# A change to a kernel

A Trainium2 kernel in Tile. Each change is traced through the code before it is run; then its result is given, and at the end why.

## The reference

~~~python
import math
import jax, jax.numpy as jnp
from jax import lax
import numpy as np
D_MODEL = 1024
BATCH = 1
SEQ = 512
DEPTH = 1
RET_HEADS = 4
RET_DK = 64
RET_DV = 128
RET_QK = RET_HEADS * RET_DK
RET_V = RET_HEADS * RET_DV
CHUNK = 128
FOX_HEADS = 8
FOX_DH = 64
FOX_W = FOX_HEADS * FOX_DH
Q_BLOCK = 128
D_FF = -(-8 * D_MODEL // (3 * 256)) * 256
ROPE_BASE = 10000.0
EPS = 1e-6
IN_SIZES = (RET_QK, RET_QK, RET_V, RET_V, FOX_W, FOX_W, FOX_W, FOX_HEADS, D_MODEL, D_MODEL)
IN_COLS = sum(IN_SIZES)
kernel_name = "hybrid_retention_fox_gated_block"
def rmsnorm(x, g):
    xf = x.astype(jnp.float32)
    y = xf * lax.rsqrt(jnp.mean(xf * xf, axis=-1, keepdims=True) + EPS)
    return (y * g.astype(jnp.float32)).astype(x.dtype)
def rotary(x, pos):
    half = x.shape[-1] // 2
    inv_freq = 1.0 / (ROPE_BASE ** (jnp.arange(half, dtype=jnp.float32) / half))
    ang = pos[:, None] * inv_freq[None, :]
    cos = jnp.cos(ang)[None, :, None, :]
    sin = jnp.sin(ang)[None, :, None, :]
    xf = x.astype(jnp.float32)
    x1, x2 = xf[..., :half], xf[..., half:]
    return jnp.concatenate([x1 * cos - x2 * sin, x1 * sin + x2 * cos], axis=-1)
def retention_chunkwise(q, k, v):
    B, S, H, dk = q.shape
    dv = v.shape[-1]
    n = S // CHUNK
    log_g = jnp.log1p(-(2.0 ** (-5.0 - jnp.arange(H, dtype=jnp.float32))))
    qc = q.astype(jnp.float32).reshape(B, n, CHUNK, H, dk)
    kc = k.astype(jnp.float32).reshape(B, n, CHUNK, H, dk)
    vc = v.astype(jnp.float32).reshape(B, n, CHUNK, H, dv)
    idx = jnp.arange(CHUNK, dtype=jnp.float32)
    diff = idx[:, None] - idx[None, :]
    decay = jnp.where(diff[None] >= 0, jnp.exp(jnp.maximum(diff, 0.0)[None] * log_g[:, None, None]), 0.0)
    scores = jnp.einsum('bnihd,bnjhd->bnhij', qc, kc) * decay[None, None]
    intra = jnp.einsum('bnhij,bnjhe->bnihe', scores, vc)
    zeta = jnp.exp((CHUNK - 1.0 - idx)[None, :] * log_g[:, None])
    chunk_kv = jnp.einsum('bnjhd,hj,bnjhe->bnhde', kc, zeta, vc)
    g_chunk = jnp.exp(CHUNK * log_g)[:, None, None]
    def step(r_prev, kv):
        return g_chunk * r_prev + kv, r_prev
    r0 = jnp.zeros((B, H, dk, dv), jnp.float32)
    _, states = lax.scan(step, r0, jnp.moveaxis(chunk_kv, 1, 0))
    states = jnp.moveaxis(states, 0, 1)
    xi = jnp.exp((idx + 1.0)[None, :] * log_g[:, None]).T
    inter = jnp.einsum('bnihd,bnhde->bnihe', qc, states) * xi[None, None, :, :, None]
    return (intra + inter).reshape(B, S, H, dv)
def forgetting_attention(q, k, v, log_f):
    B, S, H, d = q.shape
    nb = S // Q_BLOCK
    scale = 1.0 / math.sqrt(d)
    c = jnp.cumsum(log_f, axis=1).transpose(0, 2, 1)
    qh = q.transpose(0, 2, 1, 3)
    kh = k.transpose(0, 2, 1, 3)
    vh = v.transpose(0, 2, 1, 3)
    qb = qh.reshape(B, H, nb, Q_BLOCK, d).transpose(2, 0, 1, 3, 4)
    cb = c.reshape(B, H, nb, Q_BLOCK).transpose(2, 0, 1, 3)
    pos_k = jnp.arange(S)
    def block(args):
        i, q_blk, c_blk = args
        s = jnp.einsum('bhqd,bhkd->bhqk', q_blk, kh).astype(jnp.float32) * scale
        s = s + c_blk[..., None] - c[:, :, None, :]
        pos_q = i * Q_BLOCK + jnp.arange(Q_BLOCK)
        mask = pos_k[None, :] <= pos_q[:, None]
        s = jnp.where(mask[None, None], s, -jnp.inf)
        p = jax.nn.softmax(s, axis=-1)
        return jnp.einsum('bhqk,bhkd->bhqd', p.astype(vh.dtype), vh)
    out = lax.map(block, (jnp.arange(nb), qb, cb))
    return out.transpose(1, 2, 0, 3, 4).reshape(B, H, S, d).transpose(0, 2, 1, 3)
def split_cols(z):
    offs = np.cumsum(np.array(IN_SIZES))[:-1].tolist()
    return jnp.split(z, offs, axis=-1)
def setup_inputs(seed: int = 0) -> dict:
    key = jax.random.key(seed)
    ks = jax.random.split(key, 16)
    f32 = jnp.float32
    nrm = lambda k, shp: jax.random.normal(k, shp, f32)
    L = DEPTH
    return {
        "x": nrm(ks[0], (BATCH, SEQ, D_MODEL)),
        "g_mix": 1.0 + 0.02 * nrm(ks[1], (L, D_MODEL)),
        "w_in": nrm(ks[2], (L, D_MODEL, IN_COLS)) * D_MODEL ** -0.5,
        "b_forget": 1.0 + 0.5 * nrm(ks[3], (L, FOX_HEADS)),
        "g_ret_norm": 1.0 + 0.02 * nrm(ks[4], (L, RET_V)),
        "w_ret_o": nrm(ks[5], (L, RET_V, D_MODEL)) * RET_V ** -0.5,
        "g_fox_q": 1.0 + 0.02 * nrm(ks[6], (L, FOX_DH)),
        "g_fox_k": 1.0 + 0.02 * nrm(ks[7], (L, FOX_DH)),
        "w_fox_o": nrm(ks[8], (L, FOX_W, D_MODEL)) * FOX_W ** -0.5,
        "w_out": nrm(ks[9], (L, D_MODEL, D_MODEL)) * D_MODEL ** -0.5,
        "g_ffn": 1.0 + 0.02 * nrm(ks[10], (L, D_MODEL)),
        "w_gate": nrm(ks[11], (L, D_MODEL, D_FF)) * D_MODEL ** -0.5,
        "w_up": nrm(ks[12], (L, D_MODEL, D_FF)) * D_MODEL ** -0.5,
        "w_down": nrm(ks[13], (L, D_FF, D_MODEL)) * D_FF ** -0.5,
    }
def reference(x, g_mix, w_in, b_forget, g_ret_norm, w_ret_o, g_fox_q, g_fox_k, w_fox_o,
              w_out, g_ffn, w_gate, w_up, w_down):
    B, S, _ = x.shape
    pos = jnp.arange(S, dtype=jnp.float32)
    for l in range(DEPTH):
        h = rmsnorm(x, g_mix[l])
        z = h @ w_in[l]
        q_r, k_r, v_r, gt_r, q_f, k_f, v_f, f_f, a_r, a_f = split_cols(z)
        q_r = rotary(q_r.reshape(B, S, RET_HEADS, RET_DK), pos)
        k_r = rotary(k_r.reshape(B, S, RET_HEADS, RET_DK), pos) * (RET_DK ** -0.5)
        v_r = v_r.reshape(B, S, RET_HEADS, RET_DV)
        o_r = retention_chunkwise(q_r, k_r, v_r)
        mu = jnp.mean(o_r, axis=-1, keepdims=True)
        var = jnp.mean(jnp.square(o_r - mu), axis=-1, keepdims=True)
        o_r = ((o_r - mu) * lax.rsqrt(var + EPS)).reshape(B, S, RET_V) * g_ret_norm[l].astype(jnp.float32)
        o_r = (jax.nn.silu(gt_r.astype(jnp.float32)) * o_r).astype(x.dtype)
        y_r = o_r @ w_ret_o[l]
        q_f = rmsnorm(q_f.reshape(B, S, FOX_HEADS, FOX_DH), g_fox_q[l])
        k_f = rmsnorm(k_f.reshape(B, S, FOX_HEADS, FOX_DH), g_fox_k[l])
        v_f = v_f.reshape(B, S, FOX_HEADS, FOX_DH)
        log_f = jax.nn.log_sigmoid(f_f.astype(jnp.float32) + b_forget[l].astype(jnp.float32))
        o_f = forgetting_attention(q_f, k_f, v_f, log_f).reshape(B, S, FOX_W).astype(x.dtype)
        y_f = o_f @ w_fox_o[l]
        merged = (jax.nn.sigmoid(a_r.astype(jnp.float32)) * y_r.astype(jnp.float32)
                  + jax.nn.sigmoid(a_f.astype(jnp.float32)) * y_f.astype(jnp.float32)).astype(x.dtype)
        x = x + merged @ w_out[l]
        h2 = rmsnorm(x, g_ffn[l])
        ff = (jax.nn.silu(h2 @ w_gate[l]) * (h2 @ w_up[l])) @ w_down[l]
        x = x + ff
    return x
_drawn_inputs = setup_inputs
def setup_inputs(seed=0):
    import zlib
    import numpy as np
    out = dict(_drawn_inputs(seed))
    spreads = {}
    factors = {'g_mix': 3.226, 'g_ret_norm': 8.0, 'g_fox_q': 8.0, 'g_fox_k': 8.0, 'g_ffn': 11.645}
    for name, (base, spread) in spreads.items():
        noise = np.random.default_rng([zlib.crc32(name.encode()), seed]).standard_normal(out[name].shape)
        drawn = base * np.exp(spread * noise) if base else spread * noise
        out[name] = __import__('jax').numpy.asarray(drawn.astype(out[name].dtype))
    for name, factor in factors.items():
        out[name] = (out[name] * factor).astype(out[name].dtype)
    return out
~~~

## The kernel

This version passes the check below. Lines that stand in the diff are not repeated here, as marked.

~~~python
import math
from contextlib import ExitStack
import numpy as np
import concourse.bass as bass
import concourse.tile as tile
from concourse import mybir
from concourse._compat import with_exitstack
F32 = mybir.dt.float32
F32R = mybir.dt.float32r
I32 = mybir.dt.int32
BF16 = mybir.dt.bfloat16
AF = mybir.ActivationFunctionType
ALU = mybir.AluOpType
AX = mybir.AxisListType
P = 128
D = 1024
S = 512
NT = S // P
# ... lines 19 to 25 stand in the diff
NEG = -1e30
C_ID = 0
C_GMIX = C_ID + P
C_GFFN = C_GMIX + NK
# ... lines 30 to 37 stand in the diff
C_EARLY = C_MASK + P
C_COS = 0
# ... lines 40 to 48 stand in the diff
    act, mm = nc.scalar.activation, nc.tensor.matmul
    def f32(ap):
        return ap.bitcast(F32)
    cst = tc.alloc_tile_pool(name="cst", bufs=1, side="left")
    wp = tc.alloc_tile_pool(name="wp", bufs=1, side="left")
# ... lines 54 to 59 stand in the diff
    ps = tc.alloc_tile_pool(name="ps", bufs=2, space=PS)
    def bank(tag):
        return ps.tile([P, 512], F32, name=tag, tag=tag, bufs=2)
    ce = cst.tile([P, C_EARLY], F32, name="ce")
    nc.scalar.dma_start(out=ce, in_=c_early)
    ident = ce[:, C_ID:C_ID + P]
    def rsqrt(dst, ss, inv_n, shape, nm):
        v = sm.tile(shape, F32, name=nm + "v", tag=nm + "v")
        yi = sm.tile(shape, I32, name=nm + "y", tag=nm + "y")
        a = sm.tile(shape, F32, name=nm + "a", tag=nm + "a")
        y = yi.bitcast(F32)
        ts(out=v, in0=ss, scalar1=inv_n, scalar2=EPS, op0=ALU.mult, op1=ALU.add)
        ts(out=yi, in0=v.bitcast(I32), scalar1=1, scalar2=None, op0=ALU.logical_shift_right)
        ts(out=yi, in0=yi, scalar1=-1.0, scalar2=float(0x5F3759DF), op0=ALU.mult, op1=ALU.add)
        for i in range(3):
            stt(out=a, in0=y, scalar=-0.5, in1=y, op0=ALU.mult, op1=ALU.mult)
            tt(out=a, in0=a, in1=v, op=ALU.mult)
# ... lines 77 to 88 stand in the diff
        else:
            w = width // len(gain)
            for i, g in enumerate(gain):
                sl = slice(i * w, (i + 1) * w)
                act(out=h[:, sl], in_=raw[:, sl], func=AF.Copy, scale=g)
                stt(out=l[:, sl], in0=raw[:, sl], scalar=g, in1=f32(h)[:, sl], op0=ALU.mult, op1=ALU.subtract)
        return h, l
    def split_w(src, width=1024, gain=None):
        return split_raw(load_w(src, width), width, gain)
    def gmix(k):
        return ce[:, C_GMIX + k:C_GMIX + k + 1]
    def gffn(k):
        return ce[:, C_GFFN + k:C_GFFN + k + 1]
    def three(o, sh, sl, mh, ml, first, last):
        mm(o, lhsT=sh, rhs=mh, start=first, stop=False)
        mm(o, lhsT=sh, rhs=ml, start=False, stop=False)
        mm(o, lhsT=sl, rhs=mh, start=False, stop=last)
    def split_ps(src, h, l):
        nc.scalar.copy(out=h, in_=src)
        tt(out=l, in0=src, in1=f32(h), op=ALU.subtract)
    xh = hp.tile([P, NK, S], F32R, name="xh")
    xl = hp.tile([P, NK, S], F32R, name="xl")
    ss1 = cst.tile([P, NT], F32, name="ss1")
    rstd1 = cst.tile([P, NT], F32, name="rstd1")
    xts = [rtok.tile([P, 2, D], F32, name="xt", tag=f"rtok{t2}") for t2 in range(2)]
    xts = [xts[t // 2][:, t % 2, :] for t in range(NT)]
    def load_x(t):
        nc.sync.dma_start(out=xts[t], in_=x[t * P:(t + 1) * P, :])
    def turn_x(t):
        for half in range(2):
            pt = bank(("tp", "sc")[half])
            for j in range(4):
                k = half * 4 + j
                nc.tensor.transpose(out=pt[:, j * P:(j + 1) * P], in_=xts[t][:, k * P:(k + 1) * P], identity=ident)
            ptv = pt.rearrange("p (j q) -> p j q", j=4)
            split_ps(ptv, xh[:, half * 4:half * 4 + 4, t * P:(t + 1) * P], xl[:, half * 4:half * 4 + 4, t * P:(t + 1) * P])
    def stat_x(t):
        junk = ftok.tile([P, D], BF16, name="junk", tag="sq", bufs=1)
        act(out=junk, in_=xts[t], func=AF.Square, accum_out=ss1[:, t:t + 1])
        rsqrt(rstd1[:, t:t + 1], ss1[:, t:t + 1], 1.0 / D, [P, 1], "n1")
    load_x(0)
    raws = [load_w(w_tok[2, u]) for u in range(2)]
    load_x(1)
    raws += [load_w(w_tok[2, 2])]
    load_x(2)
    load_x(3)
    turn_x(0)
    first_units = [split_raw(r, 1024, [gmix(2 * u), gmix(2 * u + 1)]) for u, r in enumerate(raws)]
    first_units.append(split_w(w_tok[2, 3], 1024, [gmix(6), gmix(7)]))
    stat_x(0)
    for t in range(1, NT):
        turn_x(t)
# ... lines 141 to 155 stand in the diff
        for t in range(NT):
            rb = sm.tile([P, P], F32, name="rb", tag="rb")
            ts(out=rb, in0=ones, scalar1=r[:, t:t + 1], scalar2=None, op0=ALU.mult)
            nc.tensor.transpose(out=pb[:, t * P:(t + 1) * P], in_=rb, identity=ident)
        nc.scalar.copy(out=dst, in_=pb)
    def tok_group(src, evac, cuts=((0, 512),), us=None):
        width = 2 * cuts[-1][1]
        if us is None:
            us = [split_w(src[u], width, [gmix(2 * u), gmix(2 * u + 1)]) for u in range(4)]
        us = [(h[:, :width].rearrange("p (k c) -> p k c", k=2), l[:, :width].rearrange("p (k c) -> p k c", k=2)) for h, l in us]
        for t in range(NT):
            tq = slice(t * P, (t + 1) * P)
            accs = []
            for a, b in cuts:
                acc = bank("acc")
                for k in range(NK):
                    h, l = us[k // 2]
                    three(acc[:, :b - a], xh[:, k, tq], xl[:, k, tq], h[:, k % 2, a:b], l[:, k % 2, a:b], k == 0, k == NK - 1)
                accs.append(acc)
            evac(t, accs)
    def evac_to(dst, func):
        def f(t, accs):
            act(out=dst[:, t, :], in_=accs[0], func=func, scale=rstd1[:, t:t + 1])
        return f
    rz = rtok.tile([P, NT, 512], F32, name="rz", tag="rz")
    vr = rtok.tile([P, NT, 512], F32, name="vr", tag="rtok0")
    gs = rtok.tile([P, NT, 512], F32, name="gs", tag="rtok1")
    tok_group(None, evac_to(rz, AF.Copy), us=first_units)
    tok_group(w_tok[3], evac_to(vr, AF.Copy))
    tok_group(w_tok[4], evac_to(gs, AF.Silu))
    orh = orp.tile([P, RH, S], F32R, name="orh")
    orl = orp.tile([P, RH, S], F32R, name="orl")
# ... lines 188 to 194 stand in the diff
        z5 = rz[:, t, :].rearrange("p (a h s d) -> p a h s d", a=2, h=RH, s=2)
        z1, z2 = z5[:, :, :, 0, :], z5[:, :, :, 1, :]
        c = cosv[:, t].broadcast_to([P, 2, RH, 32])
        s = sinv[:, t].broadcast_to([P, 2, RH, 32])
        rot = rwk.tile([P, 512], F32, name="rot", tag="rot")
        r5 = rot.rearrange("p (a h s d) -> p a h s d", a=2, h=RH, s=2)
        ta = rwk.tile([P, 2, RH, 32], F32, name="ta", tag="ta", bufs=1)
        tb = rwk.tile([P, 2, RH, 32], F32, name="tb", tag="tb", bufs=1)
        gp.tensor_tensor(out=ta, in0=z1, in1=c, op=ALU.mult)
        gp.tensor_tensor(out=tb, in0=z2, in1=s, op=ALU.mult)
        gp.tensor_tensor(out=r5[:, :, :, 0, :], in0=ta, in1=tb, op=ALU.subtract)
        td = rwk.tile([P, 2, RH, 32], F32, name="td", tag="ta", bufs=1)
        tcc = rwk.tile([P, 2, RH, 32], F32, name="tcc", tag="tb", bufs=1)
# ... lines 208 to 228 stand in the diff
            rows = slice(e * 64, (e + 1) * 64)
            sp = bank("sc")
            for a in range(2):
                mm(sp[:, a * P:(a + 1) * P], lhsT=rT[rows, 2 + a, :], rhs=rT[rows, a, :], start=True, stop=True)
            tt(out=sT[:, e * 256:(e + 1) * 256], in0=sp[:, 0:256], in1=dec[:, e * 256:(e + 1) * 256], op=ALU.mult)
            o[e] = bank("av")
            for a in range(2):
                h = 2 * a + e
                os = slice(a * P, (a + 1) * P)
                mm(o[e][:, os], lhsT=sT[:, (2 * e + a) * P:(2 * e + a + 1) * P], rhs=vr[:, t, h * P:(h + 1) * P], start=True, stop=t == 0)
                if t:
                    mm(o[e][:, os], lhsT=rT[rows, 4 + a, :], rhs=st[rows, a, :], start=False, stop=True)
        o = [o[h % 2][:, (h // 2) * P:(h // 2 + 1) * P] for h in range(RH)]
        if t < NT - 1:
            kv = bank("tp")
            for h in range(RH):
                rows = slice((h % 2) * 64, (h % 2 + 1) * 64)
                mm(kv[rows, (h // 2) * P:(h // 2 + 1) * P], lhsT=kz[:, h * RDK:(h + 1) * RDK], rhs=vr[:, t, h * P:(h + 1) * P], start=True, stop=True)
            sn = rwk.tile([P, 2, P], F32, name="sn", tag="sn")
            if t == 0:
                nc.vector.tensor_copy(out=sn, in_=kv[:, 0:256].rearrange("p (a e) -> p a e", a=2))
            else:
                for a in range(2):
                    stt(out=sn[:, a, :], in0=st[:, a, :], scalar=ce[:, C_GCH + a:C_GCH + a + 1], in1=kv[:, a * P:(a + 1) * P], op0=ALU.mult, op1=ALU.add)
            st = sn
        mv = sm.tile([P, RH, 2], F32, name="mv", tag="mv")
        bs = sm.tile([P, RH, 6], F32, name="bs", tag="bs")
        r4 = sm.tile([P, RH], F32, name="r4", tag="r4")
        for h in range(RH):
            nc.vector.bn_stats(out=bs[:, h, :], in_=o[h])
            nc.vector.bn_aggr(out=mv[:, h, :], in_=bs[:, h, :])
        rsqrt(r4, mv[:, :, 1], 1.0, [P, RH], "n4")
        og = rwk.tile([P, 512], F32, name="og", tag="og", bufs=1)
        for h in range(RH):
            hs = slice(h * P, (h + 1) * P)
            ts(out=og[:, hs], in0=o[h], scalar1=mv[:, h, 0:1], scalar2=r4[:, h:h + 1], op0=ALU.subtract, op1=ALU.mult)
        tt(out=og, in0=og, in1=gs[:, t, :], op=ALU.mult)
        pt = bank("tp")
        for h in range(RH):
            nc.tensor.transpose(out=pt[:, h * P:(h + 1) * P], in_=og[:, h * P:(h + 1) * P], identity=ident)
# ... lines 269 to 284 stand in the diff
    lff = lf.rearrange("p t h -> p (t h)")
    stt(out=fa, in0=fzf, scalar=-1.0, in1=fzf, op0=ALU.mult, op1=ALU.max)
    act(out=fa, in_=fa, func=AF.Exp, scale=-1.0)
    act(out=fa, in_=fa, func=AF.Ln, bias=1.0)
    stt(out=lff, in0=fzf, scalar=0.0, in1=fa, op0=ALU.min, op1=ALU.subtract)
    cps = bank("tp")
    for t in range(NT):
# ... lines 292 to 367 stand in the diff
            hv, lv = (v[:, :1024].rearrange("p (k c) -> p k c", k=4) for v in (h, l))
            for k in range(4):
                fs = slice(m2 * P, (m2 + 1) * P)
                three(acc, hv[:, k, fs], lv[:, k, fs], mh[:, kk, :], ml[:, kk, :], kk == 0, kk == nk - 1)
                kk += 1
    sig = {}
    def gates(mp):
        for g in range(2):
            us = [split_w(w_a[g, mp, u], 1024, [gmix(4 * u + i) for i in range(4)]) for u in range(2)]
# ... lines 377 to 394 stand in the diff
        for m2 in range(2):
            m = 2 * mp + m2
            ar = bank("sc")
            feat(ur, orh, orl, 4, m2, ar)
            af = bank("av")
            feat(uf, ofh, ofl, 4, m2, af)
            s0, s1 = sig[0, m], sig[1, m]
            act(out=s0, in_=s0, func=AF.Sigmoid)
            act(out=s1, in_=s1, func=AF.Sigmoid)
            tt(out=s0, in0=ar, in1=s0, op=ALU.mult)
            tt(out=s1, in0=af, in1=s1, op=ALU.mult)
            tt(out=s0, in0=s0, in1=s1, op=ALU.add)
            nc.scalar.copy(out=mgh[:, m, :], in_=s0)
            tt(out=mgl[:, m, :], in0=s0, in1=f32(mgh)[:, m, :], op=ALU.subtract)
    sgp.release()
    ofp.release()
    orp.release()
    xp = tc.alloc_tile_pool(name="xp", bufs=1, side="right")
    xgh = xp.tile([P, NK, S], F32R, name="xgh")
    xgl = xp.tile([P, NK, S], F32R, name="xgl")
    x1 = xp.tile([P, NT, D], F32, name="x1")
    r2 = xp.tile([P, S], F32, name="r2")
    ss2 = xp.tile([P, NT], F32, name="ss2")
    rstd2 = xp.tile([P, NT], F32, name="rstd2")
    for mp in range(4):
        us = [split_w(w_o[mp, u]) for u in range(2)]
        for m2 in range(2):
            m = 2 * mp + m2
            acc = bank(("acc", "av")[m2])
            feat(us, mgh, mgl, NK, m2, acc)
            xn = xp.tile([P, S], F32, name="xn", tag="xn", bufs=2)
            tt(out=xn, in0=acc, in1=f32(xl)[:, m, :], op=ALU.add)
            tt(out=xn, in0=xn, in1=f32(xh)[:, m, :], op=ALU.add)
            act(out=xgh[:, m, :], in_=xn, func=AF.Copy, scale=gffn(m))
            stt(out=xgl[:, m, :], in0=xn, scalar=gffn(m), in1=f32(xgh)[:, m, :], op0=ALU.mult, op1=ALU.subtract)
            pt = bank("tp")
            for t in range(NT):
                nc.tensor.transpose(out=pt[:, t * P:(t + 1) * P], in_=xn[:, t * P:(t + 1) * P], identity=ident)
            nc.scalar.copy(out=x1[:, :, m * P:(m + 1) * P], in_=pt.rearrange("p (t f) -> p t f", t=NT))
    for t in range(NT):
        junk = xp.tile([P, D], BF16, name="junk2", tag="junk2", bufs=1)
        act(out=junk, in_=x1[:, t, :], func=AF.Square, accum_out=ss2[:, t:t + 1])
    rsqrt(rstd2, ss2, 1.0 / D, [P, NT], "n2")
    broadcast_cols(rstd2, r2)
    mgp.release()
    hp.release()
    fp = tc.alloc_tile_pool(name="fp", bufs=1, side="left")
    pf = fp.tile([P, NF, S], F32, name="pf")
    turn = 0
    for fp2 in range(NF // 2):
        gts = []
        us = [split_w(w_gu[0, fp2, u]) for u in range(2)]
        for m2 in range(2):
            acc = bank(("acc", "sc", "av")[turn % 3])
            turn += 1
            feat(us, xgh, xgl, NK, m2, acc)
            gt = fp.tile([P, S], F32, name="gt", tag="fa", bufs=5)
            tt(out=gt, in0=acc, in1=r2, op=ALU.mult)
            act(out=gt, in_=gt, func=AF.Silu)
            gts.append(gt)
        us = [split_w(w_gu[1, fp2, u]) for u in range(2)]
        for m2 in range(2):
            acc = bank(("acc", "sc", "av")[turn % 3])
            turn += 1
            feat(us, xgh, xgl, NK, m2, acc)
            up = fp.tile([P, S], F32, name="up", tag="fb", bufs=5)
            tt(out=up, in0=acc, in1=r2, op=ALU.mult)
            nc.gpsimd.tensor_tensor(out=pf[:, 2 * fp2 + m2, :], in0=up, in1=gts[m2], op=ALU.mult)
    accs = [bank(("tp", "acc", "sc", "av")[b // 2]) for b in range(8)]
    TAIL = 4
    parts = []
    def down(k, b):
        t, c = b // 2, b % 2
        h, l, ph, pl = parts[k]
        three(accs[b], ph[:, t * P:(t + 1) * P], pl[:, t * P:(t + 1) * P], h[:, c * 512:(c + 1) * 512], l[:, c * 512:(c + 1) * 512], k == 0, k == NF - 1)
    for k in range(NF):
        h, l = split_w(w_dn[k])
        ph = fp.tile([P, S], F32R, name="ph", tag="fa", bufs=5)
        pl = fp.tile([P, S], F32R, name="pl", tag="fb", bufs=5)
        nc.scalar.copy(out=ph, in_=pf[:, k, :])
        tt(out=pl, in0=pf[:, k, :], in1=f32(ph), op=ALU.subtract)
        parts.append((h, l, ph, pl))
        if k < NF - TAIL:
            for b in range(8):
                down(k, b)
    for b in range(8):
        for k in range(NF - TAIL, NF):
            down(k, b)
        t, c = b // 2, b % 2
        cs = slice(c * 512, (c + 1) * 512)
        ot = fp.tile([P, 512], F32, name="ot", tag="fa", bufs=5)
        tt(out=ot, in0=accs[b], in1=x1[:, t, cs], op=ALU.add)
        nc.sync.dma_start(out=out[t * P:(t + 1) * P, cs], in_=ot)
# ... lines 488 to 493 stand in the diff
    f = np.float32
    half = RDK // 2
    inv = (f(1.0) / (f(10000.0) ** (np.arange(half, dtype=f) / f(half)))).astype(f)
    ang = (np.arange(S, dtype=f)[:, None] * inv[None, :]).astype(f).astype(np.float64)
    lg = np.log1p(-(2.0 ** (-5.0 - np.arange(RH)))).astype(f)
    idx = np.arange(P, dtype=f)
    ex = lambda a: np.exp(a.astype(f).astype(np.float64)).astype(f)
    def rope(a):
        a = a.astype(f).reshape(NT, P, half).transpose(1, 0, 2)
# ... lines 503 to 509 stand in the diff
    tri = np.triu(np.ones((P, P), f))
    mask = np.where(idx[None, :] <= idx[:, None], 0, NEG).astype(f)
    return {
        "ident": np.eye(P, dtype=f), "xi": xi, "zeta": zeta, "gch": gchp, "tri": tri, "mask": mask,
        "cos": rope(np.cos(ang)), "sin": rope(np.sin(ang)), "dec": np.concatenate([dec[0], dec[2], dec[1], dec[3]], 1),
    }
_CONST = _constants()
_OUTS = [((S, D), "float32")]
# ... lines 518 to 541 stand in the diff
        "w_gu": np.stack([fm(a["w_gate"][0]), fm(a["w_up"][0])]),
        "w_dn": a["w_down"][0].reshape(NF, P, D),
    }
    return {k: np.ascontiguousarray(v) for k, v in r.items()}
def kernel(**inputs):
    import concourse.bacc as _bacc
    from concourse.bass_utils import run_bass_kernel_spmd as _run
    nc = _bacc.Bacc("TRN2", target_bir_lowering=False, num_devices=1)
    arrays, args = {}, []
    for name, v in _layout(inputs).items():
        arrays[f"in_{name}_dram"] = v
        args.append(nc.dram_tensor(f"in_{name}_dram", v.shape, mybir.dt.from_np(v.dtype), kind="ExternalInput").ap())
    for i, (shape, dtype) in enumerate(_OUTS):
        args.append(nc.dram_tensor(f"out_{i}_dram", shape, mybir.dt.from_np(np.dtype(dtype)), kind="ExternalOutput").ap())
    with tile.TileContext(nc) as tc:
        block_kernel(tc, *args)
    r = _run(nc, [arrays], core_ids=[0])
    return r.results[0]["out_0_dram"].reshape(1, S, D)
~~~

## The check

Each version is built for the chip and then run in the instruction-level simulator with its race detector on. The run must end, and the outputs must be finite and agree with the reference within bounds. A version can fail by a data race, a semaphore race, a deadlock, NaN or inf, wrong values, a read of memory that it has not written, or a refusal by the build. The simulator fills memory that was never written with NaN and refuses most reads of bytes that still belong to an earlier tile. Tile gives a tile its slot at its first write; tiles of one tag take their slots in the order in which the code first writes them, while other ready work may be reordered; a deadlock over slots is found when the kernel is built. The race detector takes semaphore waits and drains, with what follows from them, as order. Queue order serves between TensorE's matmuls and transposes, except in the row-tile case below; on another engine it does not order a compute instruction's write after an earlier compute instruction's read, whatever the distance. It also counts as data races, when nothing orders them, two engines on one PSUM bank and 32-partition quadrant, reads included; two matmuls from different row tiles of one tiling mode into one bank and quadrant; and two Pool instructions in which different Q7 cores both read or both write the same 16 partitions, the cores being counted from each operand's start partition. A wait on an engine's compute instruction covers its earlier compute instructions. Most reads of SBUF or PSUM bytes last written under another tensor's name are refused, padding included.

## Change 1, to the kernel above

~~~diff
--- before.py
+++ after.py
@@ -19,7 +19,7 @@
 NK = D // P
 RH, RDK, RDV = 4, 64, 128
 FH, FD = 8, 64
-FA = FD + 2
+CB = (0, 128, 384, 768, 1280)
 DFF = 2816
 NF = DFF // P
 EPS = 1e-6
@@ -30,8 +30,7 @@
 C_BF = C_GFFN + NK
 C_GQ = C_BF + FH
 C_GK = C_GQ + 1
-C_XI = C_GK + 1
-C_ZETA = C_XI + RH
+C_ZETA = C_GK + 1
 C_GCH = C_ZETA + RH
 C_TRI = C_GCH + 2
 C_MASK = C_TRI + P
@@ -40,9 +39,10 @@
 C_SIN = C_COS + NT * 2 * 32
 C_DEC = C_SIN + NT * 2 * 32
 C_GRET = C_DEC + RH * P
-C_LATE = C_GRET + RH * RDV
+C_XI = C_GRET + RH * RDV
+C_LATE = C_XI + 2 * P
 @with_exitstack
-def block_kernel(ctx: ExitStack, tc, x, c_early, c_late, w_vf, w_tok, w_a, w_y, w_o, w_gu, w_dn, out):
+def block_kernel(ctx: ExitStack, tc, x, c_early, c_late, w_qf, w_tok, w_a, w_y, w_o, w_gu, w_dn, out):
     nc = tc.nc
     PS = bass.MemoryType.PSUM
     tt, ts, stt = nc.vector.tensor_tensor, nc.vector.tensor_scalar, nc.vector.scalar_tensor_tensor
@@ -54,6 +54,7 @@
     hp = tc.alloc_tile_pool(name="hp", bufs=1, side="left")
     ftok = tc.alloc_tile_pool(name="ftok", bufs=1, side="left")
     rtok = tc.alloc_tile_pool(name="rtok", bufs=1, side="left")
+    drp = tc.alloc_tile_pool(name="drp", bufs=1, space=bass.MemoryType.DRAM)
     rwk = tc.alloc_tile_pool(name="rwk", bufs=2, side="left")
     sm = ctx.enter_context(tc.tile_pool(name="sm", bufs=2, side="right"))
     orp = tc.alloc_tile_pool(name="orp", bufs=1, side="right")
@@ -77,12 +78,12 @@
             stt(out=dst if i == 2 else y, in0=a, scalar=1.5, in1=y, op0=ALU.add, op1=ALU.mult)
     WU = 1040
     def load_w(src, width=1024):
-        raw = wp.tile([P, WU], F32, name="raw", tag="raw", bufs=3)
+        raw = wp.tile([P, WU], F32, name="raw", tag="raw", bufs=2)
         nc.sync.dma_start(out=raw[:, :width], in_=src)
         return raw
     def split_raw(raw, width=1024, gain=None):
-        h = wp.tile([P, WU], F32R, name="wh", tag="wh", bufs=6)
-        l = wp.tile([P, WU], F32R, name="wl", tag="wl", bufs=6)
+        h = wp.tile([P, WU], F32R, name="wh", tag="wh", bufs=5)
+        l = wp.tile([P, WU], F32R, name="wl", tag="wl", bufs=5)
         if gain is None:
             nc.scalar.copy(out=h[:, :width], in_=raw[:, :width])
             tt(out=l[:, :width], in0=raw[:, :width], in1=f32(h)[:, :width], op=ALU.subtract)
@@ -141,15 +142,11 @@
         stat_x(t)
     cl = rtok.tile([P, C_LATE], F32, name="cl")
     nc.scalar.dma_start(out=cl, in_=c_late)
-    identb = cst.tile([P, P], BF16, name="identb")
-    maskb = cst.tile([P, P], BF16, name="maskb")
     ones = cst.tile([P, P], F32, name="ones")
-    nc.gpsimd.tensor_copy(out=identb, in_=ident)
-    nc.gpsimd.tensor_copy(out=maskb, in_=ce[:, C_MASK:C_MASK + P])
     nc.gpsimd.memset(ones, 1.0)
+    mask = ce[:, C_MASK:C_MASK + P]
     gq = cst.tile([P, 1], F32, name="gq")
-    nc.gpsimd.tensor_copy(out=gq, in_=ce[:, C_GQ:C_GQ + 1])
-    nc.gpsimd.tensor_scalar_mul(gq[0:FD], gq[0:FD], FD ** -0.5)
+    nc.gpsimd.tensor_scalar_mul(gq, ce[:, C_GQ:C_GQ + 1], FD ** -0.5)
     gk = ce[:, C_GK:C_GK + 1]
     def broadcast_cols(r, dst):
         pb = bank("tp")
@@ -188,7 +185,8 @@
     cosv = cl[:, C_COS:C_SIN].rearrange("p (t a o d) -> p t a o d", t=NT, a=2, o=1)
     sinv = cl[:, C_SIN:C_DEC].rearrange("p (t a o d) -> p t a o d", t=NT, a=2, o=1)
     dec = cl[:, C_DEC:C_GRET]
-    gret = cl[:, C_GRET:C_LATE]
+    gret = cl[:, C_GRET:C_XI]
+    xiT = cl[:, C_XI:C_LATE].rearrange("p (a q) -> p a q", a=2)
     st = None
     for t in range(NT):
         gp = nc.gpsimd
@@ -208,21 +206,16 @@
         gp.tensor_tensor(out=tcc, in0=z1, in1=s, op=ALU.mult)
         gp.tensor_tensor(out=td, in0=z2, in1=c, op=ALU.mult)
         gp.tensor_tensor(out=r5[:, :, :, 1, :], in0=tcc, in1=td, op=ALU.add)
-        qx = rwk.tile([P, 256], F32, name="qx", tag="qx")
         kz = rwk.tile([P, 256], F32, name="kz", tag="kz")
-        for dst, src, o in ((qx, rot[:, 0:256], C_XI), (kz, rot[:, 256:512], C_ZETA)):
-            gp.tensor_tensor(out=dst.rearrange("p (h d) -> p h d", h=RH), in0=src.rearrange("p (h d) -> p h d", h=RH),
-                             in1=ce[:, o:o + RH].rearrange("p (h o) -> p h o", o=1).broadcast_to([P, RH, RDK]), op=ALU.mult)
+        gp.tensor_tensor(out=kz.rearrange("p (h d) -> p h d", h=RH), in0=rot[:, 256:512].rearrange("p (h d) -> p h d", h=RH),
+                         in1=ce[:, C_ZETA:C_ZETA + RH].rearrange("p (h o) -> p h o", o=1).broadcast_to([P, RH, RDK]), op=ALU.mult)
         gp.tensor_tensor(out=gs[:, t, :], in0=gs[:, t, :], in1=gret, op=ALU.mult)
         rT = rwk.tile([P, 6, P], F32, name="rT", tag="rT")
         pt = bank("tp")
         for j in range(4):
             nc.tensor.transpose(out=pt[:, j * P:(j + 1) * P], in_=rot[:, j * P:(j + 1) * P], identity=ident)
         nc.scalar.copy(out=rT[:, 0:4, :], in_=pt.rearrange("p (j q) -> p j q", j=4))
-        pt = bank("tp")
-        for j in range(2):
-            nc.tensor.transpose(out=pt[:, j * P:(j + 1) * P], in_=qx[:, j * P:(j + 1) * P], identity=ident)
-        nc.vector.tensor_copy(out=rT[:, 4:6, :], in_=pt[:, 0:256].rearrange("p (j q) -> p j q", j=2))
+        tt(out=rT[:, 4:6, :], in0=rT[:, 0:2, :], in1=xiT, op=ALU.mult)
         sT = rwk.tile([P, 512], F32, name="sT", tag="sT")
         o = [None, None]
         for e in range(2):
@@ -269,16 +262,29 @@
         tq = slice(t * P, (t + 1) * P)
         split_ps(pt.rearrange("p (h q) -> p h q", h=RH), orh[:, :, tq], orl[:, :, tq])
     vf = ftok.tile([P, NT, FH * FD], F32, name="vf")
+    qf = ftok.tile([P, NT, FH * FD], F32, name="qf")
+    kf = ftok.tile([P, NT, FH * FD], F32, name="kf")
     fz = ftok.tile([P, NT, FH], F32, name="fz")
-    def evac_vf(t, accs):
+    def norm_heads(z):
+        sq = ftok.tile([P, 512], F32, name="sq", tag="sq", bufs=1)
+        act(out=sq, in_=z, func=AF.Square)
+        s8 = sm.tile([P, FH], F32, name="s8", tag="s8")
+        r8 = sm.tile([P, FH], F32, name="r8", tag="r8")
+        nc.vector.tensor_reduce(out=s8, in_=sq.rearrange("p (h d) -> p h d", h=FH), axis=AX.X, op=ALU.add)
+        rsqrt(r8, s8, 1.0 / FD, [P, FH], "n8")
+        z3 = z.rearrange("p (h d) -> p h d", h=FH)
+        nc.gpsimd.tensor_tensor(out=z3, in0=z3, in1=r8.rearrange("p (h o) -> p h o", o=1).broadcast_to([P, FH, FD]), op=ALU.mult)
+    def evac_qf(t, accs):
         a, b = accs
         sc = rstd1[:, t:t + 1]
-        act(out=vf[:, t, 0:260], in_=a[:, 0:260], func=AF.Copy, scale=sc)
-        act(out=vf[:, t, 260:512], in_=b[:, 0:252], func=AF.Copy, scale=sc)
-        stt(out=fz[:, t, :], in0=b[:, 252:260], scalar=sc, in1=ce[:, C_BF:C_BF + FH], op0=ALU.mult, op1=ALU.add)
-    tok_group(w_vf, evac_vf, ((0, 260), (260, 520)))
-    qf = ftok.tile([P, NT, FH, FA], F32, name="qf")
-    kf = ftok.tile([P, NT, FH, FA], F32, name="kf")
+        act(out=qf[:, t, 0:256], in_=a[:, 0:256], func=AF.Copy, scale=sc)
+        act(out=qf[:, t, 256:512], in_=b[:, 0:256], func=AF.Copy, scale=sc)
+        stt(out=fz[:, t, :], in0=b[:, 256:264], scalar=sc, in1=ce[:, C_BF:C_BF + FH], op0=ALU.mult, op1=ALU.add)
+        norm_heads(qf[:, t, :])
+    def evac_kf(t, accs):
+        act(out=kf[:, t, :], in_=accs[0], func=AF.Copy, scale=rstd1[:, t:t + 1])
+        norm_heads(kf[:, t, :])
+    tok_group(w_qf, evac_qf, ((0, 256), (256, 520)))
     fzf = fz.rearrange("p t h -> p (t h)")
     fa = ftok.tile([P, NT * FH], F32, name="fa")
     lf = ftok.tile([P, NT, FH], F32, name="lf")
@@ -292,76 +298,95 @@
         for j in range(t + 1):
             lhs = ce[:, C_TRI:C_TRI + P] if j == t else ones
             mm(cps[:, t * FH:(t + 1) * FH], lhsT=lhs, rhs=lf[:, j, :], start=j == 0, stop=j == t)
-    cv = cps[:, 0:NT * FH].rearrange("p (t h) -> p t h", t=NT)
-    nc.vector.tensor_copy(out=qf[:, :, :, FD], in_=cv)
-    nc.vector.tensor_scalar_mul(kf[:, :, :, FD + 1], cv, -1.0)
-    nc.gpsimd.memset(qf[:, :, :, FD + 1], 1.0)
-    nc.gpsimd.memset(kf[:, :, :, FD], 1.0)
-    def evac_qk(dst):
-        def f(t, accs):
-            acc, sc = accs[0], rstd1[:, t:t + 1]
-            z = dst[:, t, :, 0:FD]
-            sq = ftok.tile([P, 512], F32, name="sq", tag="sq", bufs=1)
-            act(out=z, in_=acc.rearrange("p (h d) -> p h d", h=FH), func=AF.Copy, scale=sc)
-            act(out=sq, in_=acc, func=AF.Square, scale=sc)
-            s8 = sm.tile([P, FH], F32, name="s8", tag="s8")
-            r8 = sm.tile([P, FH], F32, name="r8", tag="r8")
-            nc.vector.tensor_reduce(out=s8, in_=sq.rearrange("p (h d) -> p h d", h=FH), axis=AX.X, op=ALU.add)
-            rsqrt(r8, s8, 1.0 / FD, [P, FH], "n8")
-            nc.gpsimd.tensor_tensor(out=z, in0=z, in1=r8.rearrange("p (h o) -> p h o", o=1).broadcast_to([P, FH, FD]), op=ALU.mult)
-        return f
-    tok_group(w_tok[0], evac_qk(qf))
-    tok_group(w_tok[1], evac_qk(kf))
+    cs = ftok.tile([P, NT, FH], F32, name="cs")
+    nc.vector.tensor_copy(out=cs, in_=cps[:, 0:NT * FH].rearrange("p (t h) -> p t h", t=NT))
+    pc = bank("tp")
+    for t in range(NT):
+        nc.tensor.transpose(out=pc[0:FH, t * P:(t + 1) * P], in_=cs[:, t, :], identity=ident)
+    cT = ftok.tile([FH, S], F32, name="cT")
+    nc.vector.tensor_scalar_mul(cT, pc[0:FH, :], -1.0)
+    cd = drp.tile([FH, S], F32, name="cd")
+    nc.sync.dma_start(out=cd, in_=cT)
+    tok_group(w_tok[1], evac_kf)
     rwk.release()
     rtok.release()
     fwk = tc.alloc_tile_pool(name="fwk", bufs=2, side="left")
     ofp = tc.alloc_tile_pool(name="ofp", bufs=1, side="right")
     sgp = tc.alloc_tile_pool(name="sgp", bufs=1, side="right")
     r1 = sgp.tile([P, S], F32, name="r1")
-    broadcast_cols(rstd1, r1)
     ofh = ofp.tile([P, 4, S], F32R, name="ofh")
     ofl = ofp.tile([P, 4, S], F32R, name="ofl")
-    op = None
-    for h in range(FH):
-        qT = fwk.tile([FA, S], F32, name="qT", tag="qT", bufs=2)
-        kT = fwk.tile([FA, S], F32, name="kT", tag="kT", bufs=2)
-        for dst, src, g in ((kT, kf, gk), (qT, qf, gq)):
-            pt = bank("tp")
-            for t in range(NT):
-                nc.tensor.transpose(out=pt[0:FA, t * P:(t + 1) * P], in_=src[:, t, h, :], identity=ident)
-            ts(out=dst, in0=pt[0:FA, :], scalar1=g[0:FA], scalar2=None, op0=ALU.mult)
+    def fox_bias(h):
+        cb = fwk.tile([P, CB[-1]], F32, name="cb", tag="cb", bufs=2)
+        for i in range(NT):
+            nc.sync.dma_start(out=cb[:, CB[i]:CB[i + 1]], in_=cd[h:h + 1, :(i + 1) * P].broadcast_to([P, (i + 1) * P]))
+        for i in range(NT):
+            d = slice(CB[i + 1] - P, CB[i + 1])
+            nc.gpsimd.tensor_tensor(out=cb[:, d], in0=cb[:, d], in1=mask, op=ALU.add)
+        return cb
+    def fox_scores(a):
+        tq = [fwk.tile([P, S], F32R, name="tq", tag=f"tq{e}", bufs=1) for e in range(2)]
+        tk = [fwk.tile([P, S], F32R, name="tk", tag=f"tk{e}", bufs=1) for e in range(2)]
+        kl = fwk.tile([P, S], F32R, name="kl", tag="kl", bufs=1)
+        ra, rb = slice(0, FD), slice(FD, P)
+        pk = bank("tp")
+        for t in range(NT):
+            nc.tensor.transpose(out=pk[:, t * P:(t + 1) * P], in_=kf[:, t, a * P:(a + 1) * P], identity=ident)
+        pq = bank("tp")
+        for t in range(NT):
+            nc.tensor.transpose(out=pq[:, t * P:(t + 1) * P], in_=qf[:, t, a * P:(a + 1) * P], identity=ident)
+        for e, (r, o) in enumerate(((ra, rb), (rb, ra))):
+            act(out=tk[e][r], in_=pk[r], func=AF.Copy, scale=gk[r])
+            act(out=tq[e][r], in_=pq[r], func=AF.Copy, scale=gq[r])
+            act(out=tk[e][o], in_=pk[r], func=AF.Copy, scale=gk[r])
+            stt(out=kl[r], in0=pk[r], scalar=gk[r], in1=f32(tk[e])[r], op0=ALU.mult, op1=ALU.subtract)
+            stt(out=tq[e][o], in0=pq[r], scalar=gq[r], in1=f32(tq[e])[r], op0=ALU.mult, op1=ALU.subtract)
+        pTs = []
+        for e, r in enumerate((ra, rb)):
+            cb = fox_bias(2 * a + e)
+            pT = fwk.tile([P, 5 * 384], F32, name="pT", tag="pT", bufs=3)
+            pTs.append(pT)
+            for i in range(NT):
+                n = (i + 1) * P
+                m = max(n, 256)
+                qs = slice(i * P, n)
+                sc = bank("sc")
+                mm(sc[:, :m], lhsT=tq[e][:, qs], rhs=tk[e][:, :m], start=True, stop=False)
+                mm(sc[:, :m], lhsT=tq[e][r, qs], rhs=kl[r, :m], start=False, stop=True)
+                pr = fwk.tile([P, S], F32, name="pr", tag="pr", bufs=3)
+                nm = sm.tile([P, 1], F32, name="nm", tag="nm", bufs=4)
+                rs = sm.tile([P, 1], F32, name="rs", tag="rs", bufs=4)
+                ri = sm.tile([P, 1], F32, name="ri", tag="ri", bufs=4)
+                nc.vector.tensor_tensor_reduce(out=pr[:, :n], in0=cb[:, CB[i]:CB[i + 1]], in1=sc[:, :n], scale=-1.0, scalar=3e38,
+                                               op0=ALU.add, op1=ALU.min, accum_out=nm)
+                act(out=pr[:, :n], in_=pr[:, :n], func=AF.Exp, scale=-1.0, bias=nm, accum_out=rs)
+                nc.vector.reciprocal(out=ri, in_=rs)
+                ts(out=pr[:, :n], in0=pr[:, :n], scalar1=ri, scalar2=None, op0=ALU.mult)
+                pt = bank("tp")
+                for j in range(i + 1):
+                    nc.tensor.transpose(out=pt[:, j * P:(j + 1) * P], in_=pr[:, j * P:(j + 1) * P], identity=ident)
+                dst = pT_block(pT, i)
+                src = pt[:, :n].rearrange("p (j q) -> p j q", j=i + 1)
+                if i == 3:
+                    nc.vector.tensor_copy(out=dst, in_=src)
+                else:
+                    nc.scalar.copy(out=dst, in_=src)
+        return pTs
+    def pT_block(pT, i):
+        return pT[:, i * P:i * P + (i + 1) * 384].rearrange("p (j c) -> p j c", c=384)[:, :, 0:P]
+    def fox_values(a, pTs):
         av = bank("av")
-        rs = sm.tile([P, NT], F32, name="rs", tag="rs")
-        for i in range(NT):
-            n = (i + 1) * P
-            sc = bank("sc")
-            mm(sc[:, :n], lhsT=qT[:, i * P:n], rhs=kT[:, :n], start=True, stop=False)
-            mm(sc[:, i * P:n], lhsT=identb, rhs=maskb, start=False, stop=True)
-            nm = sm.tile([P, 1], F32, name="nm", tag="nm", bufs=4)
-            nc.vector.tensor_reduce(out=nm, in_=sc[:, :n], axis=AX.X, op=ALU.max, negate=True)
-            pr = fwk.tile([P, S], F32, name="pr", tag="pr", bufs=3)
-            act(out=pr[:, :n], in_=sc[:, :n], func=AF.Exp, bias=nm, accum_out=rs[:, i:i + 1])
-            pt = bank("tp")
-            for j in range(i + 1):
-                nc.tensor.transpose(out=pt[:, j * P:(j + 1) * P], in_=pr[:, j * P:(j + 1) * P], identity=ident)
-            pT = fwk.tile([P, S], F32, name="pT", tag="pT", bufs=3)
-            if i % 2:
-                nc.scalar.copy(out=pT[:, :n], in_=pt[:, :n])
-            else:
-                nc.vector.tensor_copy(out=pT[:, :n], in_=pt[:, :n])
-            for j in range(i + 1):
-                mm(av[:, i * FD:(i + 1) * FD], lhsT=pT[:, j * P:(j + 1) * P], rhs=vf[:, j, h * FD:(h + 1) * FD], start=j == 0, stop=j == i)
-        ri = sm.tile([P, NT], F32, name="ri", tag="ri")
-        nc.vector.reciprocal(out=ri, in_=rs)
-        if h % 2 == 0:
-            op = fwk.tile([P, NT, P], F32, name="op", tag="op", bufs=2)
-        tt(out=op[:, :, (h % 2) * FD:(h % 2 + 1) * FD], in0=av[:, 0:NT * FD].rearrange("p (t d) -> p t d", t=NT),
-           in1=ri.rearrange("p (t o) -> p t o", o=1).broadcast_to([P, NT, FD]), op=ALU.mult)
-        if h % 2:
-            pt = bank("tp")
-            for t in range(NT):
-                nc.tensor.transpose(out=pt[:, t * P:(t + 1) * P], in_=op[:, t, :], identity=ident)
-            split_ps(pt, ofh[:, h // 2, :], ofl[:, h // 2, :])
+        for j in range(NT):
+            for e in range(2):
+                mm(av[e * FD:(e + 1) * FD, j * P:], lhsT=vf[:, j, (2 * a + e) * FD:(2 * a + e + 1) * FD],
+                   rhs=pTs[e][:, j * 512:j * 384 + 512], start=j == 0, stop=j == NT - 1)
+        split_ps(av, ofh[:, a, :], ofl[:, a, :])
+    pTs = fox_scores(0)
+    tok_group(w_tok[0], evac_to(vf, AF.Copy))
+    broadcast_cols(rstd1, r1)
+    fox_values(0, pTs)
+    for a in range(1, 4):
+        fox_values(a, fox_scores(a))
     def feat(src_units, mh, ml, nk, m2, acc):
         kk = 0
         for h, l in src_units:
@@ -377,18 +402,17 @@
             for m2 in range(2):
                 acc = bank("acc")
                 feat(us, xh, xl, NK, m2, acc)
-                sg = sgp.tile([P, S], F32, name="sg", tag="sg", bufs=8)
+                sg = sgp.tile([P, S], F32, name="sg", tag="sg", bufs=5)
                 tt(out=sg, in0=acc, in1=r1, op=ALU.mult)
                 sig[g, 2 * mp + m2] = sg
     gates(0)
-    gates(1)
     fwk.release()
     ftok.release()
     mgp = tc.alloc_tile_pool(name="mgp", bufs=1, side="left")
     mgh = mgp.tile([P, NK, S], F32R, name="mgh")
     mgl = mgp.tile([P, NK, S], F32R, name="mgl")
     for mp in range(4):
-        if mp > 1:
+        if mp > 0:
             gates(mp)
         ur = [split_w(w_y[0, mp])]
         uf = [split_w(w_y[1, mp])]
@@ -488,6 +512,7 @@
     fp.release()
     xp.release()
     ps.release()
+    drp.release()
     wp.release()
     cst.release()
 def _constants():
@@ -503,7 +528,7 @@
         return np.stack([a, a * f(RDK ** -0.5)], 2).reshape(P, NT * 2 * half)
     diff = idx[None, :] - idx[:, None]
     dec = [np.where(diff >= 0, ex(np.maximum(diff, 0) * lg[h]), 0).astype(f) for h in range(RH)]
-    xi = np.stack([ex((idx + f(1)) * lg[h]) for h in range(RH)], 1)
+    xi = np.stack([np.concatenate([np.tile(ex((idx + f(1)) * lg[2 * a + e]), (RDK, 1)) for e in range(2)]) for a in range(2)], 1).reshape(P, 2 * P)
     zeta = np.stack([ex((f(P - 1) - idx) * lg[h]) for h in range(RH)], 1)
     gch = ex(f(P) * lg)
     gchp = np.stack([np.repeat(gch[2 * a:2 * a + 2], 64) for a in range(2)], 1)
@@ -518,24 +543,21 @@
 def _layout(i):
     a = {k: np.asarray(v) for k, v in i.items()}
     f = np.float32
-    one = np.ones((2, 1), f)
-    pad = np.zeros((P - FA, 1), f)
     early = np.concatenate([
         _CONST["ident"], a["g_mix"][0].reshape(NK, P).T, a["g_ffn"][0].reshape(NK, P).T,
         np.broadcast_to(a["b_forget"][0], (P, FH)),
-        np.concatenate([a["g_fox_q"][0][:, None], one, pad]), np.concatenate([a["g_fox_k"][0][:, None], one, pad]),
-        _CONST["xi"], _CONST["zeta"], _CONST["gch"], _CONST["tri"], _CONST["mask"]], 1)
-    late = np.concatenate([_CONST["cos"], _CONST["sin"], _CONST["dec"], np.broadcast_to(a["g_ret_norm"][0], (P, RH * RDV))], 1)
+        np.tile(a["g_fox_q"][0], 2)[:, None], np.tile(a["g_fox_k"][0], 2)[:, None], _CONST["zeta"], _CONST["gch"], _CONST["tri"], _CONST["mask"]], 1)
+    late = np.concatenate([_CONST["cos"], _CONST["sin"], _CONST["dec"], np.broadcast_to(a["g_ret_norm"][0], (P, RH * RDV)), _CONST["xi"]], 1)
     w = a["w_in"][0]
-    def tok(c0, c1):
-        return w[:, c0:c1].reshape(4, 2, P, c1 - c0).transpose(0, 2, 1, 3).reshape(4, P, -1)
+    def tok(m):
+        return m.reshape(4, 2, P, m.shape[1]).transpose(0, 2, 1, 3).reshape(4, P, -1)
     def fm(m):
         k, n = m.shape
         return m.reshape(k // 512, 4, P, n // 256, 256).transpose(3, 0, 2, 1, 4).reshape(n // 256, k // 512, P, 1024)
     r = {
         "x": a["x"][0], "c_early": early, "c_late": late,
-        "w_vf": tok(2560, 3080),
-        "w_tok": np.stack([tok(1536, 2048), tok(2048, 2560), tok(0, 512), tok(512, 1024), tok(1024, 1536)]),
+        "w_qf": tok(np.concatenate([w[:, 1536:2048], w[:, 3072:3080]], 1)),
+        "w_tok": np.stack([tok(w[:, c:c + 512]) for c in (2560, 2048, 0, 512, 1024)]),
         "w_a": np.stack([fm(w[:, 3080:4104]), fm(w[:, 4104:5128])]),
         "w_y": np.stack([fm(a["w_ret_o"][0])[:, 0], fm(a["w_fox_o"][0])[:, 0]]),
         "w_o": fm(a["w_out"][0]),
~~~

### Trace

1. The diff, hunk by hunk.
 - Constants: `FA` goes and `CB = (0, 128, 384, 768, 1280)` appears. `C_XI` moves from `ce` to `cl`.
 - Arguments: `w_vf` becomes `w_qf`, and a DRAM pool `drp` is added.
 - Tags: `raw` goes from 3 to 2 bufs, `wh` and `wl` from 6 to 5.
 - `identb` and `maskb` go; `mask` is a view of `ce`; `gq` covers 128 rows.
 - Retention: `qx` and its two transposes give way to a multiply by `xiT`.
 - Fox projections: `qf` and `kf` become [P, 4, 512], with norms in `norm_heads`. `cs`, `cT` and DRAM `cd` carry the cumulative gate.
 - Attention is rewritten as `fox_scores` and `fox_values`, with tags `cb`, `tq0/1`, `tk0/1`, `kl`, `pT`, `pr`.
 - `sg` goes to 5 bufs and `gates(1)` moves into the loop. The host layout follows.

2. Constant columns. Early: 128+8+8+8+1+1+4+2+128+128 = 416, and the concatenation runs ident, g_mix, g_ffn, b_forget, q, k, zeta, gch, tri, mask, in the order of the offsets. Late: 256+256+512+512+256 = 1792, with xi last at `C_XI`. These agree.

3. Weights. Columns 1536, 2048, 2560 and 3072 hold q_f, k_f, v_f and f. `w_qf` is q_f plus f, 520 wide, so a unit is 1040 = `WU`. The second cut 256..520 puts f at `b[:, 256:264]`. `w_tok` is now v_f, k_f, then 0, 512, 1024, matching the uses `w_tok[1]`, `w_tok[0]`, `w_tok[2..4]`.

4. xi. `rT` row e*64+d of slab a is head 2a+e, with the query along the free axis. The new host xi repeats `lg[2*a+e]` over 64 rows and stacks a on axis 1, giving [128, 2, 128]. The product in `rT[:, 4:6, :]` therefore equals the transposed `qx`. The ACT copy writes `rT[:, 0:4, :]` under that same tile before DVE reads it.

5. Does `raw` with two bufs deadlock at the start, where three are loaded before a split? The third DMA waits for `raw` 0 to be freed. Its readers, `split_raw(r, ...)`, need only raw 0, `ce` and free `wh`/`wl` slots. None of them needs the third load, and `turn_x(0)` needs only `load_x(0)` and `ce`. The wait ends. A `tok_group` holds four `wh` of five. In the tail, `TAIL = 4` holds four of five.

6. `sg`: `gates(0)` takes 4 slots. At mp=1 four more are wanted; one is free and the other three come from mp=0 readers written earlier. No cycle.

7. Space while `fwk`, `ftok`, `ofp` and `sgp` live, in bytes.
 - cst: 1664+32+32+512+32 = 2272. wp: 2·4160+10·4160 = 49920. hp: 32768.
 - ftok: 2048+3·8192+4·128+2048 = 29184.
 - fwk: cb 10240, five tq/tk/kl 10240, pT 23040, pr 6144 = 49664.
 - Right: orp 16384, ofp 16384, sgp 2048+10240 = 12288, and sm about 2624 with 32-byte slots.
 - The sum is 211488, against 208 KiB = 212992, about what the Trainium skill's SBUF page leaves usable. It fits by about 1,300; a tag in an unprinted line could change that. The `rwk` phase totals 168416 on the left and about 19008 on the right.

8. Gate bias. `cps` holds c; `cs` copies it; the transpose of `cs[:, t, :]` gives [8, 128]; `cT` is -c. Dropping c_q is harmless, since it is constant over a softmax row. `cd` is written by one DMA and read by later broadcast DMAs; it is a Tile tile, so the dependency is recorded. `cb` segments of 128, 256, 384, 512 end at 1280, and the mask goes on the last 128 columns, the diagonal block. `mask` has query on the partition and key on the free axis, as the scores do.

9. Scores. Rows r of `tq[e]` hold qh and rows o hold ql; both halves of `tk[e]` hold kh. The K=128 matmul gives qh·kh+ql·kh, and the K=64 one adds qh·kl. For i=0, m=256 writes extra columns that nobody reads. `kl[r]` is complete before each use.
 Are the two matmuls in different row tiles of one mode in one bank? The first spans 128 rows and the second 64, so the modes differ; retention already pairs `sT` with `rT[rows, ...]` that way. The 64-row tiles of e=0 and e=1 meet in an `sc` slot only after a DVE read frees it.

10. Operands. The `stt` that writes `tq[e][o]` takes one PSUM input at r, one SBUF input at r and a scalar at r; only the output moves by 64 partitions. DVE has a single PSUM tensor input everywhere. No Pool operand is in PSUM. ACT and DVE both read `pk` and `pq`; Tile serialises a same-bank pair within a tensor, and `stt` also reads the ACT result.

11. Softmax. If `scale=-1.0` applies to the sum, `pr` is -s and `nm` is min(-s) = -max s, so `Exp` of -pr+nm is exp(s-max). The Trainium skill does not say how `tensor_tensor_reduce` orders its scale; the code reads consistently only this way. Masked entries reach 1e30 and become exp(-1e30) = 0. Normalising before the transpose matches the reference.

12. `pT`. Block (i, j) starts at 128·(i+3j). First, i=0: 0. Middle, i=2: 256, 640, 1024. Last, i=3: 384, 768, 1152, 1536, and its slice ends at 384+1536 = 1920, the width. `fox_values` reads 0:512, 512:896, 1024:1280, 1536:1664. Every block in those ranges is written, and no two coincide.

13. Values. For each e, j=0 starts over all 512 columns of two quadrants, and later j add to `j*P:`. The e halves are different quadrants, so one `start` does not clear the other's bits under the PSUM page of the Trainium skill. `stop` on the last narrow matmul has no effect there. The output row e*64+d is feature a*128+p, as `ofh[:, a, :]` needs.

14. Slots in attention. `pk` and `pq` fill both `tp` banks and are freed by the ACT and DVE reads before the first `pt`. Single-buffered `tq`, `tk` and `kl` wait for matmuls of the previous a, all written earlier. With three `pT`, pair a+1 waits on `fox_values(a)`, which precedes it. `vf` is fully written by `tok_group(w_tok[0], ...)` before `fox_values(0, pTs)`. `r1` is written before `gates(0)`.

15. Weighing. No fault is met on any traced path. The riskiest new access is the packed `pT` read, `pTs[e][:, j * 512:j * 384 + 512]`, closed by `pT_block`'s 384-column pitch. What remains is the narrow space margin and the scale convention in step 11. The version is forecast to pass.

Verdict before the run: it passes the check (chance of passing: 82 in 100).

### Result

The version passed the check.

## Why change 1 passed

A near version gave wrong values:

~~~text
output 0 (1, 512, 1024): relative error 3.266e-01 (under 2e-2 is asked for); farthest at (0, 123, 775): -168.23512268066406 for -1.6629385948181152
~~~

From that version to this one:

~~~diff
--- before.py
+++ after.py
@@ -305,5 +305,5 @@
         nc.tensor.transpose(out=pc[0:FH, t * P:(t + 1) * P], in_=cs[:, t, :], identity=ident)
     cT = ftok.tile([FH, S], F32, name="cT")
-    nc.vector.tensor_copy(out=cT, in_=pc[0:FH, :])
+    nc.vector.tensor_scalar_mul(cT, pc[0:FH, :], -1.0)
     cd = drp.tile([FH, S], F32, name="cd")
     nc.sync.dma_start(out=cd, in_=cT)
~~~

The place where this could most easily have broken is the sign of the gate bias. The reference adds `c_blk[..., None] - c[:, :, None, :]`. The kernel drops c_q, which is constant over a softmax row, so `cb` must carry -c_k. `nc.vector.tensor_scalar_mul(cT, pc[0:FH, :], -1.0)` makes it so, and `cd` and the broadcast DMAs carry it on unchanged.

`scale=-1.0` in `tensor_tensor_reduce` cannot supply the sign. It negates score and bias together, and `act(..., scale=-1.0, bias=nm, ...)` negates them back, so the softmax sees score plus `cb`.

The near version had `nc.vector.tensor_copy(out=cT, in_=pc[0:FH, :])`, so score + c_k entered the softmax. Since c is a running sum of log-sigmoids, it falls along the sequence; with the wrong sign the gate favours old keys instead of recent ones. Nothing is NaN, unordered or unwritten: the mask still applies and each row still sums to one. Hence a finite relative error of 3.266e-01, with `-168.23512268066406 for -1.6629385948181152`.

The deciding rule comes from the code, reference against kernel.

On a chip. No chip run of this version is shown, and a pass in the simulator leaves that open.

The trace in hindsight. The forecast was right. Step 8 decided it: "`cT` is -c" and the dropped c_q give the reference's bias, and step 11 follows the double negation through `Exp`. Recounted: 416 and 1792 constant columns, the 211488-byte sum with about 1,300 to spare, and the `pT` offsets up to 1920 all stand. Step 11 rested on a guess about where `scale=-1.0` applies; the pass supports that reading. Step 7's open doubt about a tag in an unprinted line is settled as to the build: the space sufficed. Step 15 named the packed `pT` read as the riskiest access, whereas the near version broke on the sign of `cT`.

To carry over. When a bias is moved out of an augmented matmul into a separately added buffer, follow its sign from the producer through every later scale factor to the exponent and compare it with the reference; a scale that negates score and bias together does not supply the bias's own sign.
